# A change to a kernel

A Trainium2 kernel in raw Bass. Each change is traced through the code before it is run; then its result is given, and at the end why.

## The inputs

From the reference program:

~~~python
D_MODEL = 1024
BATCH = 1
SEQ = 256
DEPTH = 2
CHUNK = 64
Q_BLOCK = 128
N_MIXERS = 3
EPS = 1e-6
RET_HEADS = 4
RET_DK = D_MODEL
RET_DV = 2 * D_MODEL
RET_HK = RET_DK // RET_HEADS
RET_HV = RET_DV // RET_HEADS
RET_IN = 2 * RET_DK + 2 * RET_DV
ROPE_BASE = 10000.0
FOX_HEADS = 16
FOX_HD = 64
FOX_W = FOX_HEADS * FOX_HD
FOX_IN = 4 * FOX_W + FOX_HEADS
FOX_FORGET_BIAS = 2.0
GLA_HEADS = 4
GLA_DK = D_MODEL // 2
GLA_DV = D_MODEL
GLA_HK = GLA_DK // GLA_HEADS
GLA_HV = GLA_DV // GLA_HEADS
GLA_RANK = 16
GLA_TAU = 16.0
GLA_IN = 2 * GLA_DK + 2 * GLA_DV + GLA_RANK
MAX_POS_OFFSET = 100000
DEPTH_2 = 1
ATTN_WIDTH = D_MODEL // 2
ATTN_HEADS = 8
ATTN_HEAD_DIM = ATTN_WIDTH // ATTN_HEADS
DILATED_PAIRS = ((128, 1), (512, 4), (2048, 16))
ATTN_BLOCK = 128
ROPE_THETA = 10000.0
HGRN_WIDTH = D_MODEL - ATTN_WIDTH
HGRN_EXPAND = 128
HGRN_HEADS = HGRN_WIDTH // HGRN_EXPAND
HGRN_CHUNK = 16
MIX_WIDTH = ATTN_WIDTH + HGRN_WIDTH
NORM_EPS = 1e-6
_drawn_inputs = setup_inputs
def setup_inputs(seed=0):
    out = dict(first_inputs(seed))
    for name, value in second_inputs(seed + 1).items():
        if name != "x":
            out[name + "_2"] = value
    return out
def setup_inputs(seed=0):
    import zlib
    import numpy as np
    out = dict(_drawn_inputs(seed))
    spreads = {}
    factors = {'norm_g': 4.666,
     'fox_b_f': 3.889,
     'fox_q_gain': 8.0,
     'fox_k_gain': 8.0,
     'final_g': 4.754,
     'norm1_w_2': 4.29,
     'hgrn_norm_w_2': 6.869,
     'norm2_w_2': 4.286,
     'final_norm_w_2': 2.716}
    for name, (base, spread) in spreads.items():
        noise = np.random.default_rng([zlib.crc32(name.encode()), seed]).standard_normal(out[name].shape)
        drawn = base * np.exp(spread * noise) if base else spread * noise
        out[name] = __import__('jax').numpy.asarray(drawn.astype(out[name].dtype))
    for name, factor in factors.items():
        out[name] = (out[name] * factor).astype(out[name].dtype)
    return out
~~~

## The kernel

This version passes the check below. Parts that the changes do not touch are left out, as marked.

~~~python
from contextlib import ExitStack
import concourse.bass as bass
import numpy as np
from concourse import mybir
P = 128
D = 1024
S = 256
EPS = 1e-6
FF = 2816
NEG = -1.0e30
F32 = mybir.dt.float32
F32R = mybir.dt.float32r
# ... lines 13 to 66 left out
    def wait_ge(self, sem, n):
        if n > self.passed.get(id(sem), 0):
            self.passed[id(sem)] = n
            self.eng.wait_ge(sem, n)
NR, NH, UW = 8, 3, 1024
FIRST_FOX, AHEAD = 64, (42, 44, 46, 48)
def rows_of(W, c0, w, k0, nk):
    return W[k0 * P:(k0 + nk) * P, c0:c0 + w].rearrange("(k p) n -> p k n", p=P)
def weight_stream(mod_w, W0, ret_w_out, W1, fox_w_out, W2, w_out2, WG, w_down):
    def chunk(W, c0):
        return [("w", [(rows_of(W, c0, 512, k, 2), 0)], 512) for k in range(0, 8, 2)]
    def outer(W, nk, columns=(0, 1)):
        ks = list(range(0, nk, 2))
        front = [("w", [(rows_of(W, 512 * c, 512, k, 2), 0)], 512) for k in ks[:-2] for c in columns]
        return front + [("w", [(rows_of(W, c, 512, k, 2), 0)], 512) for c in (0, 512) for k in ks[-2:]]
    def mod(layer, k, c0):
        return ("mod", [(rows_of(mod_w[layer], c0, D, k, 1), 0)], D, layer, k, c0)
    out = []
    for k in range(0, 8, 2):
        out += [("w", [(rows_of(W0, 2048, 1024, k + i, 1), 0)], 1024) for i in range(2)]
        out.append(("w", [(rows_of(W0, 4096, 512, k, 2), 0)], 512))
    main = [u for c in range(4) for u in chunk(W0, 512 * c)]
    for c0 in (4096 + 512, 2048 + 1024, 4096 + 1024, 2048 + 1536, 4096 + 1536):
        main += chunk(W0, c0)
    main += outer(ret_w_out, 16, (1, 0))
    mods = [mod(1, k, c0) for k in range(8) for c0 in (0, D)] + [mod(0, k, 2 * D) for k in range(8)]
    after = (-1, 0, 1, 2, 3, 9, 11, 13, 16, 18, 20, 23, 25, 27, 30, 32, 34, 35, 36, 38, 39, 40, 41, 42)
    fox = [u for c in range(8) for u in chunk(W1, 512 * c)]
    for n in range(-1, len(main)):
        if n >= 0:
            out.append(main[n])
        out += [fox[j] + (FIRST_FOX + j,) for j in range(4) if AHEAD[j] == n]
        out += [mods[j] for j in range(24) if after[j] == n]
    for n, u in enumerate(fox):
        if n >= 4:
            out.append(u)
        if n == 3:
            out.append(("f", [(rows_of(W1, 4096, 16, 0, 8), 0)], 16))
        if 4 <= n < 20 and n % 2 == 0:
            out.append(mod(1, (n - 4) // 2, 2 * D))
    out += outer(fox_w_out, 8)
    for c in (4, 3, 0, 1, 2, 5, 6):
        out += chunk(W2, 512 * c)
    out += outer(w_out2, 8, (1, 0))
    for c in range(5):
        out += chunk(WG, 512 * c) + chunk(WG, FF + 512 * c)
    for k in range(0, 8, 2):
        out.append(("w", [(rows_of(WG, 2560, 256, k, 2), 0), (rows_of(WG, FF + 2560, 256, k, 2), 256)], 512))
    return out + outer(w_down, 22, (1, 0))
def attention_groups(h0s):
    out = []
    for h in h0s:
        out += [(0, (h, h + 2, h + 4, h + 6)), (0, (h + 1, h + 3, h + 5, h + 7))]
        out += [(1, (h + z, h + z + 2)) for z in (0, 1, 4, 5)]
    return out
def attention_steps(n, paired):
    return [[("flip", i - 1)] * (1 <= i <= n) + [("logits", i + z) for z in range(2)] * (i < n and i % 2 == 0)
# ... lines 124 to 130 stand in the diff
    with ExitStack() as ctx:
        def sb(name, shape, dt=F32):
            return ctx.enter_context(nc.sbuf_tensor(name, shape, dt))
        sig = Signals(lambda name: ctx.enter_context(nc.semaphore(name)))
        raw = sb("raw", [P, NR, UW])
        whi = sb("whi", [P, NH, UW], F32R)
        wlo = sb("wlo", [P, NH, UW], F32R)
        ahi = sb("ahi", [P, 30, S], F32R)
        alo = sb("alo", [P, 30, S], F32R)
        x = sb("x", [P, 2, D])
        acc = sb("acc", [P, 3 * D])
        gate = sb("gate", [P, 2, D])
        head = sb("head", [P, C_DEC])
        idf = head[:, C_ID:C_ID + 128]
        tri = head[:, C_TRI:C_TRI + 128]
        invf = head[:, C_INV:C_INV + 1]
        ones_r = sb("ones", [P, P], F32R)
        ones = ones_r[:, :].bitcast(F32)
        idb = sb("idb", [P, P], BF16)
        zmd = sb("zmd", [P, 2, P])
        rows = zmd[:, 0, :]
        cols = sb("cols", [P, 44])
        mbc = sb("mbc", [P, 16])
        mb1 = sb("mb1", [P, 8])
        cact = sb("cact", [P, 8])
        AB = sb("AB", [P, 2, 16])
        st = sb("st", [P, 80])
        with nc.sbuf_tensor("arena", [P, 13888], F32) as arena:
            pass
        arena_r = sb("arena_r", [P, 13888], F32R)
        rowc = sb("rowc", [8, P])
        n1f = sb("n1f", [P, 8])
        lbs = sb("lbs", [P, 2, 4])
        gains = sb("gains", [P, 2])
        selb = sb("selb", [P, 16], BF16)
        cparts = sb("cparts", [P, 2, 112], BF16)
        cumT = sb("cumT", [P, S], BF16)
        bf = sb("bf", [P, 16])
        fz = sb("fz", [P, 4, 32])
        spare = sb("spare", [P, 1])
        G = [ctx.enter_context(nc.psum_tensor(f"G{i}", [P, 512], F32)) for i in range(4)]
        T = [ctx.enter_context(nc.psum_tensor(f"T{i}", [P, 512], F32)) for i in range(4)]
        Z = G + T
        def region(at, n):
            assert at + n <= 13888
            return arena[:, at:at + n]
        def col(t, k):
            return t[:, k:k + 1]
        g_col = cols[:, 0:16].rearrange("p (a k) -> p a k", a=2)
        n1_col, n2_col, hn_col, lb_col = cols[:, 16:24], cols[:, 24:32], cols[:, 32:36], cols[:, 36:44]
        xn0 = region(0, 2048).rearrange("p (m d) -> p m d", m=2)
        macc = region(2048, 1024).rearrange("p (r a n) -> p r a n", r=2, a=2)
        tmp_r = region(3072, 256)
        tmp_k = region(3328, 256)
        posi = region(13312, 256).bitcast(I32)
# ... lines 186 to 188 left out
        group_of = {k: g for g, ks in enumerate(SUMMED) for k in ks}
        def columns_made(g):
            return sum(2 * len(ks) + 1 for ks in SUMMED[:g]) + len(SUMMED[g]) + 1
        def x0_made(k):
            g = group_of[k]
            return columns_made(g) + SUMMED[g].index(k) + 1
        def xT_made(k):
            return 4 + k // 2 + 1
        def mod_tile(g):
            n = P * len(SUMMED[g])
# ... lines 199 to 291 left out
        def _(e):
# ... lines 293 to 307 left out
            def products(u, m, accs, a0, first, last):
                on_.wait_ge(sig["used"], item_of[u] + 1)
                if first and accs[2] is not None:
                    on_.wait_ge(*accs[2][m])
                hi, lo = tiles_of(u)
                for k in range(2):
                    kt = a0 + k
                    on_.wait_ge(*ready[kt, m])
                    ah, al = ahi[:, kt, m * P:(m + 1) * P], alo[:, kt, m * P:(m + 1) * P]
                    wh, wl = hi[:, k * 512:(k + 1) * 512], lo[:, k * 512:(k + 1) * 512]
                    o = Z[accs[m]][:, :]
                    e.matmul(o, ah, wh, start=first and k == 0, stop=False)
                    e.matmul(o, ah, wl, start=False, stop=False)
                    done = e.matmul(o, al, wh, start=False, stop=last and k == 1)
                done.then_inc(sig["g"], 1)
                products_n[0] += 1
                done_at[u, m] = products_n[0]
# ... lines 325 to 345 left out
            def unit(u, accs, a0, first, last):
                for m in range(2):
                    products(u, m, accs, a0, first, last)
# ... lines 349 to 354 left out
            def keep_warm(n):
                on_.wait_ge(sig["ones"], 1)
                for _ in range(n):
                    e.matmul(T[3][:, :], warm[:, 0:P], warm, start=True, stop=True)
            keep_warm(9)
# ... lines 360 to 363 left out
            keep_warm(16)
# ... lines 365 to 374 left out
                    ready[slot + k0 + k, m] = (sig["x_split"], 4 * p + (2 + 2 * (k // 2) if n < 4 else 1 + k))
            def turn_x0(b):
                on_.wait_ge(sig["xn"], 2 if b < 2 else 4)
                transposes(G[b], [xn0[:, m, k * P:(k + 1) * P] for k in (2 * b, 2 * b + 1) for m in range(2)], "x0_turned")
            def own_rows(g, i, a):
                r0 = VECTOR_ROWS[g]
                o = sums_at(SUMMED[g][i], a)
                for r in range(r0, 8):
                    for c in range(0, P, 32):
                        e.matmul(o[c:c + 32, :], mod_tile(g)[:, a, r, i * P + c:i * P + c + 32], cact[:, r:r + 1].to_broadcast([P, 32]),
                                 start=i == 0 and a == 0 and r == r0, stop=False)
            def other_rows(g, i, a):
                on_.wait_ge(sig["macc"], g + 1)
                for c in range(0, P, 32):
                    d = e.matmul(sums_at(SUMMED[g][i], a)[c:c + 32, :], macc[:, g % 2, a, i * P + c:i * P + c + 32], ones[:, 0:32],
                                 start=False, stop=a == 1 and i == len(SUMMED[g]) - 1)
                return d
            def shift_scale(g):
                on_.wait_ge(sig["cact"], 1)
                on_.wait_ge(sig["ones"], 2)
                for i, n in mod_in[g]:
                    on_.wait_ge(sig[f"mod_in{i}"], n)
                for i in range(len(SUMMED[g])):
                    for a in range(2):
                        own_rows(g, i, a)
                for i in range(len(SUMMED[g])):
                    for a in range(2):
                        d = other_rows(g, i, a)
                d.then_inc(sig["sums"], 1)
                for k in SUMMED[g]:
                    for m in range(2):
                        ready[k, m] = (sig["x0"], k + 1)
            def rows_unit(u, k, columns=(0, 1)):
                on_.wait_ge(sig["used"], item_of[u] + 1)
                on_.wait_ge(*ready[k, 0])
                hi, lo = tiles_of(u)
                for c in columns:
                    wh, wl = hi[:, c * 512:(c + 1) * 512], lo[:, c * 512:(c + 1) * 512]
                    for m in range(2):
                        ah, al = ahi[:, k, m * P:(m + 1) * P], alo[:, k, m * P:(m + 1) * P]
                        o = G[2 * c + m][:, :]
                        e.matmul(o, ah, wh, start=k == 0, stop=False)
                        e.matmul(o, ah, wl, start=False, stop=False)
                        done = e.matmul(o, al, wh, start=False, stop=k == 7)
                    done.then_inc(sig["g"], 1)
                    products_n[0] += 1
                    done_at[u, c] = products_n[0]
            on_.wait_ge(sig["filled"], 1)
            on_.wait_ge(sig["rows_in"], 16 * 9)
            t = bank("rows", sig["rows_read"], 3)
            e.transpose(t[:, 0:P], rows[:, :], idf).then_inc(sig["rows_turned"], 1)
# ... lines 426 to 441 stand in the diff
                    rows_unit(u, k, (1,))
                else:
                    rows_unit(u, k)
# ... lines 445 to 453 stand in the diff
            ring[:] = [(sig["sg"], 1), (sig["sg"], 2), (sig["mod0"], columns_made(1)), (sig["mod0"], columns_made(4))]
            at[0] = 2
            def scores(h):
                on_.wait_ge(sig["rope"], 4 * h + 20)
                t = bank(("scores", h), sig["ST"], h + 1)
                for a in range(2):
                    e.matmul(t[:, 0:256], kT[:, 2 * h + a, 0:128], qT[:, 2 * h + a, :], start=a == 0, stop=a == 1)
                for a in range(2):
                    d = e.matmul(t[:, 256:384], kT[:, 2 * h + a, 128:256], qT[:, 2 * h + a, 128:256], start=a == 0, stop=a == 1)
                d.then_inc(sig["scores"], 1)
            u = 12
            for c in range(4):
                b = c % 2
                accs = pair(b)
                for k in range(4):
                    for z in range(2):
                        products_turned(u, z, accs, 2 * k, k == 0, k == 3)
                    u += 1
                    if c == 3 and k >= 2:
                        scores(k - 2)
                for z in range(2):
                    freed(b, z, "rope", 4 * (2 * c + z) + 2)
            def weigh(h):
                on_.wait_ge(sig["vh"], 2 * h + 2)
                on_.wait_ge(sig["ST"], h + 1)
                t = bank(("weigh", h, 0), sig["normed"], 2 * h + 1)
                e.matmul(t[:, :], ST[:, h, 0:128], vh[:, h % 2, 0, :], start=True, stop=True).then_inc(sig["weigh"], 1)
                t = bank(("weigh", h, 1), sig["normed"], 2 * h + 2)
                e.matmul(t[:, :], ST[:, h, 128:256], vh[:, h % 2, 0, :], start=True, stop=False)
                e.matmul(t[:, :], ST[:, h, 256:384], vh[:, h % 2, 1, :], start=False, stop=True).then_inc(sig["weigh"], 1)
            lefts = [0]
            def left(tiles, slot, sem, n, at_bank=None):
                on_.wait_ge(sig[sem], n)
                i = lefts[0] = lefts[0] + 1
                t = bank(("left", i), sig["left_lo"], i, at_bank)
                transposes(t, tiles, "left_turned")
                for k in range(2):
                    for m in range(2):
                        ready[slot + k, m] = (sig["left_lo"], i)
            def left_on(h, k):
                left([on[:, h % 2, m, (k + i) * P:(k + i + 1) * P] for i in range(2) for m in range(2)],
                     8 + 4 * h + k, "gated", 2 * h + 2)
            def after_ss(part):
                if part == 0:
                    on_.wait_ge(sig["used"], SS1 + 1)
                    bank("ss1", sig["mod1"], 2)
                t = T[bank_of["ss1"]]
                for j in range(4 * part, 4 * part + 4):
                    for c in range(0, P, 32):
                        d = e.matmul(t[c:c + 32, j:j + 1], acc[:, j * P + c:j * P + c + 32], ones[:, 0:1], start=True, stop=True)
                if part == 3:
# ... lines 505 to 537 left out
            for m in range(2):
                products(u + 1, m, (0, 1, None), 22, False, True)
                for i in range(2):
                    products(u + 2 + i, m, (2, 3, None), 20 + 2 * i, False, i == 1)
# ... lines 542 to 580 left out
            for m in range(2):
                for k in range(4):
                    products(u + k, m, accs, 2 * k, k == 0, k == 3)
# ... lines 584 to 767 left out
            for k in range(4):
                for m in range(2):
                    products(u, m, accs, 16 + 2 * k, k == 0, k == 3)
# ... lines 771 to 911 left out
            for m in range(2):
                products(u + 1, m, (0, 1, None), 20, False, True)
                products(u + 2, m, (2, 3, None), 18, False, False)
                if m == 0:
                    products(u + 3, m, (2, 3, None), 20, False, True)
# ... lines 917 to 935 left out
        def _(e):
# ... lines 937 to 974 left out
            def ring_to(u):
                while done[0] <= item_of[u]:
                    item()
            def root(o, ss, n, name, at_, act_name, act_n):
                ts(o, ss, 1.0 / n, EPS, ALU.mult, ALU.add, name)
                on_.wait_ge(sig[act_name], act_n)
                e.reciprocal(o, o).then_inc(sig[name], 1)
            e.memset(warm, 1.0).then_inc(sig["ones"], 1)
            on_.wait_ge(sig["id_in"], 16)
            ts(ones_r[:, :], idf, 0.0, 1.0, ALU.mult, ALU.add, "ones")
            mod_n = [0]
            def mod_sums(g, r0, r1):
                raw0, o = mod_tile(g), macc[:, g % 2, :, 0:P * len(SUMMED[g])]
                on_.wait_ge(sig["cact"], 1)
                on_.wait_ge(sig["sums"], max(g - 1, 0))
                for r in range(r0, r1):
                    i, n = mod_in[g][r // 4 if len(SUMMED[g]) > 1 else 0]
                    on_.wait_ge(sig[f"mod_in{i}"], n)
                    on_.wait_ge(sig["mod_sum"], mod_n[0] if r else 0)
                    a = raw0[:, :, r, :]
                    last = r == VECTOR_ROWS[g] - 1
                    mod_n[0] += not last
                    if r == 0:
                        ts(o, a, col(cact, 0), None, ALU.mult, None, "mod_sum")
                    else:
                        stt(o, a, col(cact, r), o, ALU.mult, ALU.add, "macc" if last else "mod_sum")
            def modulated(g):
                k, n = SUMMED[g][0], len(SUMMED[g])
                both = T[2 + k // 4][:, 64 * (k % 4):64 * (k % 4) + 64 * n].rearrange("p (k a n) -> p k a n", a=2, n=32)
                on_.wait_ge(sig["sums"], g + 1)
                on_.wait_ge(sig["columns"], 3)
                for i in range(n):
                    ts(AB[:, 0, k + i:k + i + 1], both[:, i, 1, 0:1], mb1[:, k + i:k + i + 1], g_col[:, 0, k + i:k + i + 1], ALU.add, ALU.mult, "mod0")
                tt(AB[:, 0, 8 + k:8 + k + n], both[:, :, 0, 0], mbc[:, k:k + n], ALU.add, "mod0")
            def x0_full(k):
                on_.wait_ge(sig["mod0"], columns_made(group_of[k]))
                on_.wait_ge(sig["xn"], xT_made(k))
                on_.wait_ge(sig["x0"], k - 3)
                ts(stage0[:, k % 4, :], xT[:, k, :], col(AB[:, 0, :], k), col(AB[:, 0, :], 8 + k), ALU.mult, ALU.add, "mod0")
            def x0_low(k):
                on_.wait_ge(sig["h_hi"], k + 1)
                on_.wait_ge(sig["mod0"], x0_made(k))
                tt(alo[:, k, :], stage0[:, k % 4, :], ahi[:, k, :].bitcast(F32), ALU.subtract, "x0")
            on_.wait_ge(sig["sq"], 2)
            ts(st[:, 0:2], st[:, 0:2], 1.0 / D, EPS, ALU.mult, ALU.add, "rms")
            on_.wait_ge(sig["rms_act"], 1)
            e.reciprocal(st[:, 0:2], st[:, 0:2]).then_inc(sig["rms"], 1)
            mod_sums(0, 0, 4)
            on_.wait_ge(sig["rows_turned"], 1)
            t = T[bank_of["rows"]]
            copy(cols[:, 0:44], t[:, 8:52], "columns")
            copy(mbc[:, :], t[:, 54:70], "columns")
            ts(mb1[:, :], t[:, 62:70], 1.0, None, ALU.add, None, "columns")
            mod_sums(0, 4, VECTOR_ROWS[0])
            copy(gains[:, 1:2], t[:, 53:54], "rows_read")
            ts(gains[:, 0:1], t[:, 52:53], 0.125, None, ALU.mult, None, "rows_read")
            on_.wait_ge(sig["columns"], 1)
# ... lines 1032 to 1044 stand in the diff
            ring_to(11)
            tt(lbs[:, 0, :], lb_col[:, 0:4], lb_col[:, 4:8], ALU.subtract, "rows_read")
            def x_split(n, slot, k0, m, stage, pairs=(0, 1)):
                p = SPLIT_ORDER.index(n)
                ms = slice(m * P, m * P + P)
                for z in pairs:
                    b = slot + k0 + 2 * z
                    on_.wait_ge(sig["x_act"], 2 * p + z + 1)
                    copy(ahi[:, b:b + 2, ms], stage[:, (2 * p + z) % 4, :, :], "x_split")
                    on_.wait_ge(sig["x_split"], 4 * p + 1 + 2 * z)
                    tt(alo[:, b:b + 2, ms], stage[:, (2 * p + z) % 4, :, :], ahi[:, b:b + 2, ms].bitcast(F32), ALU.subtract, "x_split")
            def x_low(n, slot, k0, m, scale):
                p = SPLIT_ORDER.index(n)
                t, ms = T[bank_of["x", n]], slice(m * P, m * P + P)
                on_.wait_ge(sig["x_act"], 2 * p + 2)
                for k in range(4):
                    b = slot + k0 + k
                    stt(alo[:, b, ms], t[:, k * P:(k + 1) * P], scale(k0 + k), ahi[:, b, ms].bitcast(F32), ALU.mult, ALU.subtract, "x_split")
            stage1 = acc[:, 2048:3072].rearrange("p (z n s) -> p z n s", z=4, n=2)
            def rope(n, src):
                on_.wait_ge(sig["sincos"], 2)
                on_.wait_ge(sig["rope"], 4 * n)
                A, B = (rot[:, i, :].rearrange("p (t n) -> p t n", t=2) for i in range(2))
                s = src[:, :].rearrange("p (t n) -> p t n", t=2)
                tt(A, s, bc(cs[:, 0, None, :], P, 2, S), ALU.mult, "rope")
                tt(B, s, bc(cs[:, 1, None, :], P, 2, S), ALU.mult, "rope")
                o = (qT, kT)[n // 4]
                b = 2 * (n % 4)
                on_.wait_ge(sig["rope"], 4 * n + 2)
                tt(o[:, b, :], A[:, 0, :], B[:, 1, :], ALU.subtract, "rope")
                tt(o[:, b + 1, :], B[:, 0, :], A[:, 1, :], ALU.add, "rope")
            def angles(part):
                BIG, PI = 12582912.0, 3.1415925
                if part == 0:
                    on_.wait_ge(sig["small_in"], 48)
                    copy(posf, posi, "posf")
                    on_.wait_ge(sig["small_in"], 48)
                    on_.wait_ge(sig["posf"], 1)
                    ts(tmp_r, posf, invf, None, ALU.mult, None, "angle")
                    on_.wait_ge(sig["angle"], 1)
                    ts(tmp_k, tmp_r, 1.0 / (2 * np.pi), BIG, ALU.mult, ALU.add, "angle")
                    on_.wait_ge(sig["angle"], 2)
                    ts(tmp_k, tmp_k, BIG, None, ALU.subtract, None, "angle")
                elif part == 1:
                    for i, step in enumerate((6.28125, 1014 * 2.0 ** -19, 2 * np.pi - 6.28125 - 1014 * 2.0 ** -19)):
                        on_.wait_ge(sig["angle"], 3 + i)
                        stt(tmp_r, tmp_k, -step, tmp_r, ALU.mult, ALU.add, "angle")
                else:
                    on_.wait_ge(sig["angle"], 6)
                    ts(tmp_k, tmp_r, np.pi / 2, -2 * np.pi, ALU.is_gt, ALU.mult, "angle")
                    on_.wait_ge(sig["angle"], 7)
                    stt(tmp_k, tmp_r, np.pi / 2, tmp_k, ALU.add, ALU.add, "angle")
# ... lines 1097 to 1247 left out
            for c in range(4):
# ... lines 1249 to 1263 left out
                if c == 0:
                    ring_to(u + 2)
                    on_.wait_ge(sig["forget_pe"], 2)
                    on_.wait_ge(sig["small_in"], 48)
# ... lines 1268 to 1647 left out
        def _(e):
# ... lines 1649 to 1659 left out
            def ring_to(u):
                while done[0] <= item_of[u]:
                    n = done[0]
                    done[0] += 1
                    if items[n][0] == "mod":
                        continue
                    on_.wait_ge(sig[f"raw{n % NR}"], landed[n])
                    if items[n][0] == "f":
                        act(narrow[:, :, 0, :], raw_tile(n).rearrange("p (k n) -> p k n", n=16), ACT.Copy, "narrow_hi")
                        continue
                    v = unit_of[n]
                    if v in own_tiles:
                        on_.wait_ge(sig["scores"], 4)
                        on_.wait_ge(sig["weigh"], 8)
                        on_.wait_ge(sig["ST"], 4)
                    elif before_it(v) is not None:
                        on_.wait_ge(sig["g"], done_at[before_it(v), 1])
                    act(tiles_of(v)[0], raw_tile(n), ACT.Copy, "hi")
            def x_act(n, stage, k0, f, scale, shift=None, halves=(0, 1)):
                p = SPLIT_ORDER.index(n)
                t = T[bank_of["x", n]]
                on_.wait_ge(sig["x_turned"], n + 1)
                for z in halves:
                    on_.wait_ge(sig["x_split"], 4 * (p - 2) + 3 + z)
                    for i in range(2):
                        k = 2 * z + i
                        act(stage[:, (2 * p + z) % 4, i, :], t[:, k * P:(k + 1) * P], f, "x_act" if i else None,
                            scale=scale(k0 + k), bias=shift(k0 + k) if shift else 0.0)
            def x_high(n, slot, k0, m, scale):
                p = SPLIT_ORDER.index(n)
                t, ms = T[bank_of["x", n]], slice(m * P, m * P + P)
                on_.wait_ge(sig["x_turned"], n + 1)
                for k in range(4):
                    act(ahi[:, slot + k0 + k, ms], t[:, k * P:(k + 1) * P], ACT.Copy, "x_act" if k % 2 else None, scale=scale(k0 + k))
            def sqrt_table():
                on_.wait_ge(sig["ones"], 2)
                act(spare[:, 0:1], ones[:, 0:1], ACT.Sqrt)
            lefts = [0]
            def left_high(slot):
                i = lefts[0] = lefts[0] + 1
                on_.wait_ge(sig["left_turned"], i)
                act(ahi[:, slot:slot + 2, :], T[bank_of["left", i]][:, :].rearrange("p (k n) -> p k n", k=2), ACT.Copy, "left_hi")
            e.dma_start(head[:, 0:128], consts[:, 0:128]).then_inc(sig["id_in"], 16)
            e.dma_start(rowc[:, :], c_in.rearrange("a (r n) -> (a r) n", n=P)).then_inc(sig["c_in"], 16)
            on_.wait_ge(sig["c_turned"], 1)
            act(cact[:, :], T[bank_of["c"]][:, 0:8], ACT.Silu, "cact")
            for m in range(2):
                on_.wait_ge(sig[f"x_in{m}"], 16)
                act(xn0[:, m, :], x[:, m, :], ACT.Square, "sq", accum=st[:, m:m + 1])
            on_.wait_ge(sig["rms"], 1)
            act(st[:, 0:2], st[:, 0:2], ACT.Sqrt, "rms_act")
            def normal(k0):
                on_.wait_ge(sig["rms"], 2)
                for m in range(2):
                    act(xn0[:, m, k0 * P:(k0 + 4) * P], x[:, m, k0 * P:(k0 + 4) * P], ACT.Copy, "xn", scale=col(st, m))
            def x0_copy(b):
                on_.wait_ge(sig["x0_turned"], b + 1)
                act(xT[:, 2 * b:2 * b + 2, :], G[b][:, :].rearrange("p (k n) -> p k n", k=2), ACT.Copy, "xn")
            def x0_high(k):
                on_.wait_ge(sig["mod0"], columns_made(group_of[k]))
                on_.wait_ge(sig["xn"], xT_made(k))
# ... lines 1721 to 1732 stand in the diff
                return lambda k: col(AB[:, layer, :], k)
            def mod_shift(layer):
                return lambda k: col(AB[:, layer, :], 8 + k)
            stage1 = acc[:, 2048:3072].rearrange("p (z n s) -> p z n s", z=4, n=2)
            def values_of(h, c, b):
                on_.wait_ge(sig["g"], c)
                on_.wait_ge(sig["weigh"], 2 * h - 2)
                for m in range(2):
                    act(vh[:, h % 2, m, :], G[2 * b + m][:, :], ACT.Copy, "vh")
            def gates_of(h, banks):
                for m in range(2):
                    on_.wait_ge(sig["gated"], 2 * h + m - 1)
                    act(sgr[:, m, :], banks[m][:, :], ACT.Silu, "sg")
            values_of(0, done_at[10, 0], 0)
            ring_to(13)
            values_of(1, done_at[10, 1], 1)
            on_.wait_ge(sig["g"], done_at[11, 1])
            gates_of(0, T[0:2])
            ring_to(14)
            on_.wait_ge(sig["x0"], 8)
            e.dma_start(dec, consts[:, C_DEC:C_DEC + 1536].rearrange("p (h n) -> p h n", h=4)).then_inc(sig["dec_in"], 16)
            u = 12
            for c in range(4):
                for k in range(4):
                    ring_to(u + 2)
                    u += 1
                    if c == 0 and k == 2:
                        on_.wait_ge(sig["rows_read"], 4)
                        act(lbs[:, 1, :], lbs[:, 0, :], ACT.Sigmoid, "lb", scale=-1.0)
                        on_.wait_ge(sig["lb"], 1)
                        act(lbs[:, 0, :], lbs[:, 0, :], ACT.Sigmoid, "lb")
                    elif c == 0 and k == 3:
                        on_.wait_ge(sig["angle"], 10)
                        act(cs[:, 0, :], tmp_k, ACT.Sin, "sincos")
                        act(cs[:, 1, :], tmp_r, ACT.Sin, "sincos")
            def weigh_roots(h):
                for m in range(2):
                    mv = st[:, 20 + 2 * m:22 + 2 * m]
                    on_.wait_ge(sig["weigh_dve"], 10 * h + 3 * m + 3)
                    act(mv[:, 1:2], mv[:, 1:2], ACT.Sqrt, "weigh_act")
            def normalise(h):
                for m in range(2):
                    on_.wait_ge(sig["weigh_dve"], 10 * h + 8 + 2 * m)
                    on_.wait_ge(sig["left_turned"], 2 * h - 2)
                    act(on[:, h % 2, m, :], T[bank_of["weigh", h, m]][:, :], ACT.Identity, "normed",
                        scale=st[:, 21 + 2 * m:22 + 2 * m], bias=st[:, 2 + m:3 + m])
            def chunk_of(between):
                nonlocal u
                for k in range(4):
                    ring_to(u + 2)
                    u += 1
# ... lines 1784 to 2063 left out
            e.dma_start(fn, final_nw.rearrange("(a n) -> a n", a=1).partition_broadcast(P).rearrange("p a n -> p (a n)")).then_inc(sig["fn_in"], 16)
# ... lines 2065 to 2082 left out
                on_.wait_ge(sig["rms2"], 3)
                on_.wait_ge(sig["hid"], 2 * c - 2)
                for m in range(2):
                    act(sgt[:, c % 2, m, 0:w], G[m][:, 0:w], ACT.Silu, "silu", scale=col(st, 72 + m))
                if c < 5:
                    for k in range(4):
                        ring_to(u + 2)
                        u += 1
            for n in range(18):
                ring_to(min(u + 2, len(item_of) - 1))
                u += 1
                if n == 0:
                    left_high(20)
            sqrt_table()
            ring_to(len(item_of) - 1)
            out_v = out[0].rearrange("(m p) d -> p m d", p=P)
            def normal_out(m, cs_):
                on_.wait_ge(sig["rms3"], 3 * m + 2)
                on_.wait_ge(sig["xf"], 2 * m + 1 + (cs_.stop > 512))
                act(xn1[:, m, cs_], xf[:, m, cs_], ACT.Copy, "out_act", scale=col(st, 72 + m))
                on_.wait_ge(sig["out_act"], m + 1)
                e.dma_start(out_v[:, m, cs_], xn1[:, m, cs_]).then_inc(sig["stored"], 16)
            square(0, 0, 3, 1)
            square(1, 0, 3, 2)
            root(0, 3)
            square(0, 1, 3, 3)
            normal_out(0, slice(512, 1024))
            for z in range(2):
                cs_ = slice(512 + 256 * z, 768 + 256 * z)
                on_.wait_ge(sig["res3"], 4 + z)
                act(xn1[:, 1, cs_], x[:, 1, cs_], ACT.Square, "sq3", accum=col(st, (74, 67)[z]))
            on_.wait_ge(sig["rms3"], 4)
            on_.wait_ge(sig["sq3"], 5)
            act(col(st, 73), col(st, 67), ACT.Sqrt, "rms3_act", scale=1.0 / D, bias=col(st, 79))
            normal_out(1, slice(0, 320))
        @block.gpsimd
        def _(e):
            on_ = Once(e)
            def fill(o, v, name):
                e.memset(o, v).then_inc(sig[name], 1)
            fill(rows[:, :], 0.0, "filled")
            on_.wait_ge(sig["filled"], 1)
            for o, a in ((rows[8:24, :], norm_g.rearrange("a (r n) -> (a r) n", n=P)),
                         (rows[54:70, :], mod_b[0:1, 0:2 * D].rearrange("a (r n) -> (a r) n", n=P)),
                         (rows[24:32, :], norm1_w.rearrange("a (r n) -> (a r) n", n=P)),
                         (rows[32:40, :], norm2_w.rearrange("a (r n) -> (a r) n", n=P)),
                         (rows[40:44, :], hgrn_nw.rearrange("a (r n) -> (a r) n", n=P)),
                         (rows[44:52, :], lb_logits.rearrange("a (r n) -> (a r) n", n=P)),
                         (rows[70:78, :], final_g.rearrange("(r n) -> r n", n=P)),
                         (rows[52:53, :].rearrange("p (a n) -> p a n", a=2), fox_q_gain.partition_broadcast(2).rearrange("a p n -> p a n")),
                         (rows[53:54, :].rearrange("p (a n) -> p a n", a=2), fox_k_gain.partition_broadcast(2).rearrange("a p n -> p a n"))):
# ... lines 2134 to 2141 stand in the diff
            e.dma_start(head[:, C_INV:C_INV + P], consts[:, C_INV:C_INV + P]).then_inc(sig["small_in"], 16)
# ... lines 2143 to 2148 stand in the diff
            on_.wait_ge(sig["head2_in"], 32)
            on_.wait_ge(sig["rows_turned"], 1)
            fill(zmd[:, 0, :], 0.0, "masks")
            e.tensor_copy(zmd[:, 1, :], head[:, C_MD:C_MD + P]).then_inc(sig["masks"], 1)
            e.tensor_copy(selb[:, :], head[:, C_SEL:C_SEL + 16]).then_inc(sig["masks"], 1)
            on_.wait_ge(sig["rope"], 32)
            fill(gate[:, 1, :], 0.0, "acc_zero")
            on_.wait_ge(sig["acc_zero"], 2)
            e.dma_start(gate[0:1, 1, :], mod_b[1:2, 2 * D:3 * D]).then_inc(sig["acc_in"], 16)
            on_.wait_ge(sig["weigh"], 8)
            on_.wait_ge(sig["left_turned"], 8)
            on_.wait_ge(sig["res0"], 8)
            fill(va[:, :, :, 64:65], 1.0, "v_one")
            on_.wait_ge(sig["fox_logits"], len(FOX))
            e.dma_start(fg, final_g.rearrange("(a n) -> a n", a=1).partition_broadcast(P).rearrange("p a n -> p (a n)")).then_inc(sig["mix_in"], 16)
            e.dma_start(lvl.rearrange("p l n -> p (l n)"), consts[:, C_LVL:C_LVL + 192]).then_inc(sig["mix_in"], 16)
            on_.wait_ge(sig["fox_flip"], len(FOX))
            on_.wait_ge(sig["fox_values"], len(FOX))
            for b in (0, 2):
                fill(SH[:, b, :, :], 0.0, "v_one")
            fill(vaw[:, :, :, 64:65], 1.0, "v_one")
        @block.sync
        def _(e):
            on_ = Once(e)
            def load_mod(g):
                n, o = P * len(SUMMED[g]), mod_tile(g)
                on_.wait_ge(sig["sums"], (0, 0, 1, 2, 2)[g])
                for part in range(len(SUMMED[g])):
                    r0, nr = 4 * part, 8 // len(SUMMED[g])
                    for a in range(2):
                        e.dma_start(o[:, a, r0:r0 + nr, :], rows_of(mod_w[0], D * a + P * SUMMED[g][0], n, r0, nr)).then_inc(sig[f"mod_in{mod_in[g][part][0]}"], 16)
            before = {0: 0, 3: 1, 6: 2, 9: 3, 10: 4}
            for m in range(2):
                e.dma_start(x[:, m, :], x_in[0, m * P:(m + 1) * P, :]).then_inc(sig[f"x_in{m}"], 16)
            for n, (_, srcs, w, *_) in enumerate(items):
                if n in before:
                    load_mod(before[n])
                t = raw_tile(n)
                if n >= NR:
                    on_.wait_ge(sig["used"], n - NR + 1)
                for src, at in srcs:
                    e.dma_start(t.rearrange("p (k n) -> p k n", n=w)[:, :, at:at + src.shape[2]], src).then_inc(sig[f"raw{n % NR}"], 16)
            out_v = out[0].rearrange("(m p) d -> p m d", p=P)
            on_.wait_ge(sig["out0"], 1)
            e.dma_start(out_v[:, 0, 0:512], xn1[:, 0, 0:512]).then_inc(sig["stored"], 16)
            on_.wait_ge(sig["out1"], 1)
            e.dma_start(out_v[:, 1, 320:1024], xn1[:, 1, 320:1024]).then_inc(sig["stored"], 16)
            on_.wait_ge(sig["stored"], 64)
_INS = ["x", "c", "positions", "mod_w", "mod_b", "norm_g", "ret_w_in", "ret_w_out", "fox_w_in", "fox_b_f",
        "fox_q_gain", "fox_k_gain", "fox_w_out", "final_g", "norm1_w_2", "w_in_2", "lb_logits_2",
        "hgrn_norm_w_2", "w_out_2", "norm2_w_2", "w_gate_up_2", "w_down_2", "final_norm_w_2"]
# ... lines 2200 to 2215 left out
~~~

## The check

Each version is built for the chip and then run in the instruction-level simulator with its race detector on. The run must end, and the outputs must be finite and agree with the reference within bounds. A version can fail by a data race, a semaphore race, a deadlock, NaN or inf, wrong values, a read of memory that it has not written, or a refusal by the build. The simulator fills memory that was never written with NaN and refuses most reads of bytes that still belong to an earlier tile. The race detector takes semaphore waits and drains, with what follows from them, as order. Queue order serves between TensorE's matmuls and transposes, except in the row-tile case below; on another engine it does not order a compute instruction's write after an earlier compute instruction's read, whatever the distance. It also counts as data races, when nothing orders them, two engines on one PSUM bank and 32-partition quadrant, reads included; two matmuls from different row tiles of one tiling mode into one bank and quadrant; and two Pool instructions in which different Q7 cores both read or both write the same 16 partitions, the cores being counted from each operand's start partition. A wait on an engine's compute instruction covers its earlier compute instructions. Most reads of SBUF or PSUM bytes last written under another tensor's name are refused, padding included.

## Change 1, to the kernel above

~~~diff
--- before.py
+++ after.py
@@ -124,7 +124,7 @@
             + ([("values", i - 3 + z) for z in range(2)] * (i >= 3 and i % 2 == 1) if paired else [("values", i - 2)] * (i >= 2)) for i in range(n + 2)]
 SPLIT_ORDER = list(range(12))
 SUMMED = [(0, 1), (2, 3), (4, 5), (6,), (7,)]
-VECTOR_ROWS = [5, 5, 5, 5, 5]
+VECTOR_ROWS = [5, 5, 5, 4, 3]
 def program(nc, x_in, c_in, pos_in, mod_w, mod_b, norm_g, ret_w_in, ret_w_out, fox_w_in, fox_b_f,
             fox_q_gain, fox_k_gain, fox_w_out, final_g, norm1_w, w_in2, lb_logits, hgrn_nw, w_out2,
             norm2_w, w_gate_up, w_down, final_nw, consts, out):
@@ -426,16 +426,17 @@
             turn_x0(0)
             turn_x0(1)
             keep_warm(3)
+            shift_scale(0)
             turn_x0(2)
             turn_x0(3)
             keep_warm(6)
-            shift_scale(0)
-            keep_warm(6)
-            on_.wait_ge(sig["xn"], 8)
+            on_.wait_ge(sig["xn"], 6)
             for k in range(8):
                 u = 3 * (k // 2) + k % 2
-                if k == 7:
-                    rows_unit(u, k)
+                if k == 0:
+                    rows_unit(u, k, (0,))
+                    on_.wait_ge(sig["xn"], 8)
+                    rows_unit(u, k, (1,))
                 elif k == 6:
                     rows_unit(u, k, (0,))
                     shift_scale(4)
@@ -445,9 +446,9 @@
                 if k % 2:
                     if k == 1:
                         on_.wait_ge(sig["rows_read"], 3)
-                    products(u + 1, 0, (4, 5, None), k - 1, k == 1, k == 7)
                     if k < 7:
                         shift_scale(k // 2 + 1)
+                    products(u + 1, 0, (4, 5, None), k - 1, k == 1, k == 7)
                     products(u + 1, 1, (4, 5, None), k - 1, k == 1, k == 7)
             for n in range(4):
                 g_free[n] = (sig["vh"], n + 1)
@@ -1032,13 +1033,17 @@
             tt(n1f[:, :], t[:, 70:78], n1_col, ALU.mult, "rows_read")
             for g, us in enumerate(((0, 1, 2), (3, 4, 5), (6, 7, 8), (9,), (10, 11))):
                 if g:
-                    mod_sums(g, 0, 4)
+                    mod_sums(g, 0, min(4, VECTOR_ROWS[g]))
                     mod_sums(g, 4, VECTOR_ROWS[g])
+                if g == 4:
+                    ring_to(us[0])
                 modulated(g)
                 for k in SUMMED[g]:
                     x0_full(k)
+                if g == 0:
+                    x0_low(0)
                 ring_to(us[0])
-                for k in SUMMED[g]:
+                for k in SUMMED[g][g == 0:]:
                     x0_low(k)
                 for u in us[1:]:
                     ring_to(u)
@@ -1721,12 +1726,15 @@
                 act(ahi[:, k, :], xT[:, k, :], ACT.Identity, "h_hi", scale=col(AB[:, 0, :], k), bias=col(AB[:, 0, :], 8 + k))
             normal(0)
             normal(4)
-            for b in range(4):
+            for b in range(2):
                 x0_copy(b)
             for g, us in enumerate(((0, 1, 2), (3, 4, 5), (6, 7, 8), (9,), (10, 11))):
                 ring_to(us[0])
                 for k in SUMMED[g]:
                     x0_high(k)
+                if g == 0:
+                    for b in range(2, 4):
+                        x0_copy(b)
                 ring_to(us[-1])
             ring_to(12)
             def mod_scale(layer):
@@ -2134,8 +2142,7 @@
                 e.dma_start(o, a).then_inc(sig["rows_in"], 16)
             fill(cparts[:, :, :], 0.0, "filled")
             fill(acc[:, :], 0.0, "acc_zero")
-            on_.wait_ge(sig["x0"], 8)
-            e.dma_start(posi, pos_in.partition_broadcast(P).rearrange("p a n -> p (a n)")).then_inc(sig["small_in"], 16)
+            on_.wait_ge(sig["mod0"], columns_made(2))
             e.dma_start(bf[:, :], fox_b_f.partition_broadcast(P).rearrange("p a n -> p (a n)")).then_inc(sig["small_in"], 16)
             on_.wait_ge(sig["id_in"], 16)
             e.tensor_copy(idb[:, :], idf).then_inc(sig["masks"], 1)
@@ -2143,6 +2150,8 @@
             on_.wait_ge(sig["acc_zero"], 1)
             e.dma_start(acc[0:1, 0:2 * D], mod_b[1:2, 0:2 * D]).then_inc(sig["acc_in"], 16)
             e.dma_start(acc[0:1, 2 * D:3 * D], mod_b[0:1, 2 * D:3 * D]).then_inc(sig["acc_in"], 16)
+            on_.wait_ge(sig["x0"], 8)
+            e.dma_start(posi, pos_in.partition_broadcast(P).rearrange("p a n -> p (a n)")).then_inc(sig["small_in"], 16)
             on_.wait_ge(sig["used"], 12)
             e.dma_start(head[:, C_MO:C_DEC], consts[:, C_MO:C_DEC]).then_inc(sig["head2_in"], 16)
             e.dma_start(head[:, C_TRI:C_TRI + P], consts[:, C_TRI:C_TRI + P]).then_inc(sig["head2_in"], 16)
~~~

### Trace

1. The hunks in order.
 - `VECTOR_ROWS` for groups 3 and 4 becomes 4 and 3. This touches `macc`, the `mod_sum` counts and the row ranges of `own_rows`.
 - PE: `shift_scale(0)` moves ahead of `turn_x0(2)` and `turn_x0(3)`, one `keep_warm(6)` goes, `xn` 8 becomes 6, and k=0 is split by columns (banks G0/G1, then G2/G3).
 - PE: `shift_scale(k//2+1)` goes before `products(u+1, 0, ...)` (banks T0, T1 against T2/T3).
 - DVE: a `min` bound, `ring_to(10)` before `modulated(4)`, and `x0_low(0)` before `ring_to(0)`.
 - ACT: `x0_copy(2)` and `x0_copy(3)` move after `x0_high(0)` and `x0_high(1)`.
 - Pool: the `posi` DMA moves later. A wait `mod0 >= columns_made(2)` replaces `x0 >= 8` ahead of `bf`, `idb`, `head[C_INV]` and the `acc` rows.

2. Row ranges. For g=4, `mod_sums(4, 0, min(4, 3))` runs r=0,1,2. At r=2 `last = r == VECTOR_ROWS[g] - 1` holds and `macc` is incremented. `mod_sums(4, 4, 3)` is an empty range with waits already passed. For g=3, r=3 is last. Without the `min`, r=3 would run past the last row, so the bound matters. `own_rows` starts at 4 or 3 and ends at 7: eight rows in all, one `start` at `r == r0`. `macc` rises once per group, as `sig["macc"], g + 1` expects. Each `mod_sum` wait uses the running `mod_n`, so fewer rows shift nothing.

3. Does the early `shift_scale(0)` wait on something behind it? It needs `cact`, `ones` 2, `mod_in` and `macc` 1. DVE gives `macc` after `rows_turned`, which PE issues before the transposes, and after `rms`, which rests on x and, through ACT's queue, on `c_turned`, which PE issues earlier still. `load_mod(0)` waits for `sums` 0. No cycle.

4. Banks around it. `modulated` reads `T[2 + k // 4]`, so groups 0 and 1 sit in T2 and groups 2 to 4 in T3. `keep_warm` writes T3 only, and its last call precedes group 2. The `c` bank is released by `cact`, which `shift_scale` waits for. The bank for "rows" is left out. `rows_read` 3 is awaited just before the products into T0/T1, which suggests one of those; that wait remains before the first `products`.

5. DVE reads and PE writes of one bank. `shift_scale(1)` writes T2, which `modulated(0)` reads. PE reaches it after `rows_unit(0, 0)`, which waits for `ready[0, 0]` = `x0` 1, and `x0_low(0)` follows `modulated(0)` on DVE. The engine's queue is FIFO and a wait covers earlier instructions. `shift_scale(3)` follows k=5 (`x0` 6), after `modulated(2)`. `shift_scale(4)` follows the first half of k=6 (`x0` 7), after `modulated(3)`. All ordered before the `start` matmul in the shared bank.

6. G banks. `xn` is 4 after `normal`, then 5, 6, 7, 8 for copies 0 to 3. `rows_unit(u, k, (0,))` writes `G[2 * c + m]` = G0 and G1, drained at `xn` 6. Columns (1,) write G2 and G3 after `xn` 8. The two calls record `done_at[0,0]` and `done_at[0,1]` as 1 and 2, the same order as one call. k=7 now falls to the `else`, which still calls `rows_unit(u, k)`.

7. ACT order. `x0_high(0)` needs `mod0` 3 and `xn` 5; `x0_high(1)` the same. `mod0` 3 comes from `modulated(0)`, which needs `sums` 1, now issued ahead of `turn_x0(2)`. Copies 2 and 3 then wait for `x0_turned` 3 and 4, which PE issues without needing ACT beyond `xn` 4. `x0_full(2)` waits for `xn` 6, `x0_full(4)` for 7, `x0_full(6)` for 8. Each later reader names its copy.

8. Does some write rely on `sums` 1 implying that all transposes of `xn0` are done? `stage0` is in lines left out. `x0_full(0)` and `x0_full(1)` write slots 0 and 1 after `sums` 1, while `turn_x0(2)` may still be reading columns 512 to 1023 of `xn0`. Were `stage0` laid over one half of `xn0`, slots 0 and 1 would cover columns 0 to 511, already turned; slots 2 and 3 follow `sums` 2, which PE signals after every transpose. The likely overlay is therefore harmless, though the placement is not printed.

9. DVE order for group 0. `x0_low(0)` waits for `h_hi` 1; ACT gives it after its own `ring_to(0)`, which needs raw data only. `SUMMED[0][True:]` is `(1,)`, and the other groups slice from 0, so each k runs once and `x0` counts in order. The `mod0` order is unchanged: `modulated`, then `x0_full`.

10. `ring_to(10)` before `modulated(4)`. With `NH` = 3, unit 10 most likely reuses unit 7's slot. Unit 7 is `rows_unit` at k=5, needing `x0` 6 and `used` for unit 7, both from group 2. `shift_scale(4)` needs `macc` 5, issued before this `ring_to`. ACT's `hi` for unit 10 waits for its raw data, whose load waits for `sums` 2 and `used` 3, and on the same unit 7. No circle.

11. Products after `shift_scale`. At k=1, `shift_scale(1)` needs `macc` 2, which DVE computes at the start of g=1 after `ring_to(2)`. Unit 5 then waits for products of unit 2, which PE issues right after. At k=3, `macc` 3 comes after `ring_to(5)`, released by unit 2, already behind. At k=5, `macc` 4 comes after `ring_to(8)`, released by unit 5's products at k=3. `load_mod(2)` waits for `sums` 1 and the last two for `sums` 2. Each link points backwards.

12. Pool. `columns_made(2)` = 5 + 5 + 2 + 1 = 13, met once `modulated(2)` ends, hence after `sums` 3 and every `keep_warm`. `bf`, `idb` and `head` are own tensors. The `acc` row DMAs still follow `acc_zero` 1, and `fill(acc)` was never behind `x0`. `posi` still waits for `x0` 8. The three `small_in` DMAs total 48, and the printed readers wait for the full 48, so issue order is free; the Trainium skill's DMA page allows only the full count to mean that data landed.

13. Weighing. No certain fault. The riskiest new access is `x0_full` on `stage0` against the later reads of `xn0`, its placement unseen; next is `rows_unit(0, 0, (0,))` into G0/G1, closed by `on_.wait_ge(sig["xn"], 6)`. T2 and T3 reuse is closed by `ready[k, m] = (sig["x0"], k + 1)`. The forecast is a pass, with a data race as the main residue.

Verdict before the run: it passes the check (chance of passing: 86 in 100).

### Result

The version passed the check. It also gave the right result on a Trainium2 chip.

## Why change 1 passed

A near version failed with a data race:

~~~text
RaceCondition: Single-core race (core 0)
READ(arena) without proper synchronization with prior op WRITE(arena) which is DVE instruction #67, but this READ is only synchronized with DVE instructions through #66.
[cut]
~~~

From that version to this one:

~~~diff
--- before.py
+++ after.py
@@ -1034,5 +1034,5 @@
             for g, us in enumerate(((0, 1, 2), (3, 4, 5), (6, 7, 8), (9,), (10, 11))):
                 if g:
-                    mod_sums(g, 0, 4)
+                    mod_sums(g, 0, min(4, VECTOR_ROWS[g]))
                     mod_sums(g, 4, VECTOR_ROWS[g])
                 if g == 4:
~~~

The place that could most easily have broken is the new `VECTOR_ROWS[4]` = 3 beside `mod_sums(g, 0, 4)`. Unbounded, group 4 runs r=0 to 3. `last = r == VECTOR_ROWS[g] - 1` holds at r=2, so that `stt` increments `macc` and leaves `mod_n[0]` unchanged. The `stt` at r=3 reads `o`, which r=2 has just written, but its wait `on_.wait_ge(sig["mod_sum"], mod_n[0] if r else 0)` reaches only r=1.

That fits the near version's message: a READ of `arena` synchronized through DVE #66 while the WRITE is DVE #67. The message is cut and names no reader; likely the write is r=2 and the read r=3.

`min(4, VECTOR_ROWS[g])` ends group 4 at r=2, so nothing on VectorE accumulates after the `macc` increment. Group 3 (4 rows) was safe either way. The passing kernel before the change had 5 everywhere, so its last row always lay in the second call.

The rule comes from the message, and the Trainium skill's VectorE page agrees: the DRAIN does not make a same-engine read-after-write safe. By the code, the near version could also add row 3 twice, since `own_rows` starts at 3 and r=3 on VectorE adds the same row to `macc`; whether it does is open, because the `macc` increment at r=2 does not hold TensorE back until r=3 is done; its values were not run.

The trace in hindsight. Step 2 decided it: it ran `mod_sums(4, 0, min(4, 3))` as r=0,1,2 and said that without the bound "r=3 would run past the last row". It did not spell out the missing wait between r=2 and r=3 that the near version's run shows. No step's conclusion is false. One detail of step 8 is: `turn_x0(2)` reads columns 512 to 767 of `xn0`, and `turn_x0(3)` reads 768 to 1023. Steps 4 (the "rows" bank), 8 (the placement of `stage0`) and 10 and 11 (slot reuse and `before_it`) rested on left-out lines or a guess. The pass settles the outcome of those doubts, with no race and no deadlock, though not the guessed placements themselves.

To carry over. When a per-group row count becomes smaller than a fixed loop bound, check that the row marked last really ends the loop, because its increment goes to a different semaphore from the one the next accumulation waits on.
